# A change to a kernel

A Trainium2 kernel in Tile. Each change is traced through the code before it is run; then its result is given, and at the end why.

## The inputs

From the reference program:

~~~python
D_MODEL = 1024
BATCH = 1
SEQ = 256
DEPTH = 2
MEM_LEN = 256
POOL_WIDTH = 512
POOL_GROUPS = 4
POOL_WINDOWS = (2, 4, 8, 16)
POOL_GROUP_DIM = POOL_WIDTH // POOL_GROUPS
SGU_WIDTH = 512
SGU_GROUPS = 4
SGU_GROUP_DIM = SGU_WIDTH // SGU_GROUPS
CHUNK = 128
IN_COLS = POOL_WIDTH + 2 * SGU_WIDTH + 2 * D_MODEL
XATTN_HEADS = 4
XATTN_HEAD_DIM = D_MODEL // XATTN_HEADS
D_FF = 2816
N_EXPERTS = 8
TOP_K = 2
D_FF_EXPERT = 3584
N_DENSE = (DEPTH + 1) // 2
N_MOE = DEPTH // 2
EPS = 1e-6
kernel_name = "hybrid_pool_sgu_xattn_moe_trunk"
_drawn_inputs = setup_inputs
def setup_inputs(seed: int = 0) -> dict:
    key = jax.random.key(seed)
    ks = jax.random.split(key, 32)
    f32 = jnp.float32
    def nrm(k, shape, scale):
        return jax.random.normal(k, shape, f32) * scale
    def gain(k, shape):
        return 1.0 + 0.02 * jax.random.normal(k, shape, f32)
    return {
        "x": nrm(ks[0], (BATCH, SEQ, D_MODEL), 1.0),
        "mem": nrm(ks[1], (BATCH, MEM_LEN, D_MODEL), 1.0),
        "norm_mem": gain(ks[2], (D_MODEL,)),
        "norm_mix": gain(ks[3], (DEPTH, D_MODEL)),
        "w_in": nrm(ks[4], (DEPTH, D_MODEL, IN_COLS), D_MODEL ** -0.5),
        "pool_mix": nrm(ks[5], (DEPTH, POOL_GROUPS, POOL_GROUP_DIM, POOL_GROUP_DIM), POOL_GROUP_DIM ** -0.5),
        "pool_scale": 1.0 + 0.1 * jax.random.normal(ks[6], (DEPTH, POOL_WIDTH), f32),
        "sgu_ln_g": gain(ks[7], (DEPTH, SGU_WIDTH)),
        "sgu_ln_b": nrm(ks[8], (DEPTH, SGU_WIDTH), 0.02),
        "w_spatial": nrm(ks[9], (DEPTH, SGU_GROUPS, CHUNK, CHUNK), CHUNK ** -0.5),
        "b_spatial": 1.0 + 0.1 * jax.random.normal(ks[10], (DEPTH, SGU_GROUPS, CHUNK), f32),
        "w_branch_a": nrm(ks[11], (DEPTH, POOL_WIDTH, D_MODEL), POOL_WIDTH ** -0.5),
        "w_branch_b": nrm(ks[12], (DEPTH, SGU_WIDTH, D_MODEL), SGU_WIDTH ** -0.5),
        "w_out": nrm(ks[13], (DEPTH, D_MODEL, D_MODEL), D_MODEL ** -0.5),
        "norm_xattn": gain(ks[14], (DEPTH, D_MODEL)),
        "w_xq": nrm(ks[15], (DEPTH, D_MODEL, D_MODEL), D_MODEL ** -0.5),
        "w_xkv": nrm(ks[16], (DEPTH, D_MODEL, 2 * D_MODEL), D_MODEL ** -0.5),
        "w_xo": nrm(ks[17], (DEPTH, D_MODEL, D_MODEL), D_MODEL ** -0.5),
        "norm_ffn": gain(ks[18], (DEPTH, D_MODEL)),
        "w_ff_gu": nrm(ks[19], (N_DENSE, D_MODEL, 2 * D_FF), D_MODEL ** -0.5),
        "w_ff_down": nrm(ks[20], (N_DENSE, D_FF, D_MODEL), D_FF ** -0.5),
        "w_router": nrm(ks[21], (N_MOE, D_MODEL, N_EXPERTS), D_MODEL ** -0.5),
        "w_moe_gu": nrm(ks[22], (N_MOE, N_EXPERTS, D_MODEL, 2 * D_FF_EXPERT), D_MODEL ** -0.5),
        "w_moe_down": nrm(ks[23], (N_MOE, N_EXPERTS, D_FF_EXPERT, D_MODEL), D_FF_EXPERT ** -0.5),
        "norm_final": gain(ks[24], (D_MODEL,)),
    }
def setup_inputs(seed=0):
    import zlib
    import numpy as np
    out = dict(_drawn_inputs(seed))
    spreads = {}
    factors = {'norm_mem': 4.905,
     'sgu_ln_g': 4.553,
     'sgu_ln_b': 4.648,
     'norm_xattn': 8.0,
     'norm_final': 8.166,
     'norm_ffn': 2.996}
    for name, (base, spread) in spreads.items():
        noise = np.random.default_rng([zlib.crc32(name.encode()), seed]).standard_normal(out[name].shape)
        drawn = base * np.exp(spread * noise) if base else spread * noise
        out[name] = __import__('jax').numpy.asarray(drawn.astype(out[name].dtype))
    for name, factor in factors.items():
        out[name] = (out[name] * factor).astype(out[name].dtype)
    return out
~~~

## The kernel

This version passes the check below. Parts that the changes do not touch are left out, as marked.

~~~python
from contextlib import ExitStack
import numpy as np
import concourse.bass as bass
import concourse.tile as tile
from concourse import mybir
from concourse.bass import ds
from concourse._compat import with_exitstack
F32 = mybir.dt.float32
F32R = mybir.dt.float32r
I32 = mybir.dt.int32
U32 = mybir.dt.uint32
AF = mybir.ActivationFunctionType
ALU = mybir.AluOpType
AX = mybir.AxisListType
PSUM = bass.MemoryType.PSUM
D = 1024
T = 256
NT = 2
KB = 8
DEPTH = 2
HEADS = 4
D_FF = 2816
NE = 8
D_FE = 3584
EPS = 1e-6
WINDOWS = (2, 4, 8, 16)
BIG = 4096.0
NJ = D_FF // 256
EJ = D_FE // 512
EC = 6 * EJ
C_BAND = 0
C_FIRST = C_BAND + 512
C_OFF = C_FIRST + 512
C_END = C_OFF + 64
K_PART = 128
K_RANK = 129
K_LESS = 137
K_END = 145
S_WSP = 0
S_MIX = 512
S_END = 1024
S_LN = S_END
V_SCALE = 0
V_BSP = 4
V_END = 8
BACC = {"dynamic_dma_scratch_size": 1024}
LOOK_FIRST = 3
LOOK = 2
LOOK_PHASE = 2
SPARE = {15: "r8", 17: "w4"}
WEIGHT_BUFS = {"raw": 15, "whi": 4, "wlo": 4}
ACT_BUFS = {"w4": 2, "w2": 9, "r8": 4, "sel": 2}
SPLIT = ((0, 0), (0, 1), (1, 0))
RANK = (-1, 4, 0, 1, 5, 2, 6, 3)
NARROW = (1, 4, 6)
FEW = 4
LAST = ((0, 0, (0, 1)), (0, 1, (0, 1)), (1, 0, (0, 1)), (1, 1, (0,)), (1, 1, (1,)))
def nothing():
    pass
class Trunk:
    def __init__(self, ctx, tc, a, out):
        self.tc, self.nc, self.a, self.out = tc, tc.nc, a, out
        ep = ctx.enter_context
        self.cp = ep(tc.tile_pool(name="const", bufs=1))
        self.wp = Slots(ep(tc.tile_pool(name="weights", bufs=1)), WEIGHT_BUFS)
        self.ap = Slots(ep(tc.tile_pool(name="act", bufs=1)), ACT_BUFS)
        self.sp = ep(tc.tile_pool(name="small", bufs=4))
        self.pp = ep(tc.tile_pool(name="psum", bufs=8, space=PSUM))
        self.cst = self.cp.tile([128, K_END], F32, name="cst")
        self.x = [self.cp.tile([128, D], F32, name=f"x{t}") for t in range(NT)]
        self.pending = []
        self.fetched = None
        self.nhalf = self.cp.tile([128, NT], F32, name="nhalf")
        head = self.cp.tile([128, 128 + KB], F32, name="head")
        self.head, self.ident, self.mem_g = head, head[:, :128], head[:, 128:]
        self.scl = self.cp.tile([128, DEPTH * V_END], F32, name="scl")
        mem_r = self.cp.tile([128, NT], F32, name="mem_r")
        self.mem_r = [mem_r[:, t:t + 1] for t in range(NT)]
    def bank(self):
        return self.pp.tile([128, 512], F32, name="bank", tag="bank")
    def small(self, n, dt=F32):
        return self.sp.tile([128, n], dt, name=f"small{n}", tag=f"small{n}{dt}")
    def fetch(self, src, tag="raw"):
        if tag == "w4":
            raw = [self.ap.tile([128, 1024], F32, name="raw", tag=tag) for _ in range(2)]
            for h in range(2):
                self.fetched = self.nc.sync.dma_start(raw[h], src[:, h * 1024:(h + 1) * 1024])
            return raw
        raw = (self.wp if tag == "raw" else self.ap).tile([128, 2048], F32, name="raw", tag=tag)
        self.fetched = self.nc.sync.dma_start(raw, src)
        return [raw[:, :1024], raw[:, 1024:]]
    def half(self, r, pool=False):
        hi = self.wp.tile([128, 2, 512], F32R, name="whi")
        lo = self.wp.tile([128, 2, 512], F32R, name="wlo")
        h2 = hi.rearrange("p a b -> p (a b)")
        i = self.nc.scalar.activation(h2, r, AF.Copy)
        engine = self.nc.gpsimd if pool else self.nc.vector
        j = engine.tensor_tensor(lo.rearrange("p a b -> p (a b)"), r, h2.bitcast(F32), op=ALU.subtract)
        self.halved = i, j
        return hi, lo
    def weights(self, src):
        raw = self.fetch(src)
        return [self.half(raw[0]), self.half(raw[1])]
    def products(self, terms, first, last, late=None):
        mm = self.nc.tensor.matmul
        seen = set()
        for ps, a, w in terms:
            for v in a:
                mm(ps, v, w[0], start=first and id(ps) not in seen, stop=False)
                seen.add(id(ps))
        def low():
            left = [id(ps) for ps, _, _ in terms]
            for ps, a, w in terms:
                left.remove(id(ps))
                mm(ps, a[0], w[1], start=False, stop=last and id(ps) not in left)
        if late is None:
            low()
# ... lines 118 to 121 left out
    def split(self, hi, lo, src, engine=None):
        self.nc.scalar.activation(hi, src, AF.Copy)
        (engine or self.nc.vector).tensor_tensor(lo, src, hi.bitcast(F32), op=ALU.subtract)
    def accumulate(self, ps, lhs, halves, k0=0, first=True, last=True):
        for j, (hi, lo) in enumerate(halves):
            self.products([(ps, lhs(k0 + 2 * j + i), (hi[:, i], lo[:, i])) for i in range(2)],
                          first and j == 0, last and j == len(halves) - 1)
            if j == min(1, len(halves) - 1):
                self.flush()
        return ps
    def block(self, lhs, w, i, nchunk, ahead=None):
        stream = ahead or Stream(self, [w[c] for c in range(i * nchunk, (i + 1) * nchunk)])
        def one(t):
            return self.accumulate(self.bank(), lhs[t], stream.take(2 * nchunk))
        return [lambda: one(0), lambda: one(1)]
    def rstd(self, ms, r=None, n=1):
        v = self.small(n)
        self.nc.gpsimd.tensor_scalar_add(v, ms, EPS)
        r = self.small(n) if r is None else r
        self.nc.gpsimd.tensor_tensor(r, v, self.nhalf[:, :n], op=ALU.pow)
        return r
    def gain(self, row, g=None):
        g = self.wp.tile([128, 2048], F32, name="gain", tag="raw")[:, :D] if g is None else g
        with self.tc.issue_after(self.fetched.ins) if self.fetched else ExitStack():
            self.nc.sync.dma_start(g, bass.AP(tensor=row.tensor, offset=row.offset, ap=[[0, 128], [1, D]]))
        return g
    def rms(self, pool, x, g):
        nc = self.nc
        hn = pool.tile([128, D], F32, name="hn", tag="w4")
        ms = self.small(1)
        nc.scalar.activation(hn, x, AF.Square, scale=1.0 / 32.0, accum_out=ms)
        r = self.rstd(ms)
        nc.vector.scalar_tensor_tensor(hn, x, r, g, op0=ALU.mult, op1=ALU.mult)
        return hn
    def new_t(self, pool, tag="r8"):
        v = pool.tile([128, 2, KB, 128], F32R, name="tsplit", tag=tag)
        return v[:, 0], v[:, 1]
    def transpose_half(self, src, q, dst, scale=None):
        ps = self.bank()
        for i in range(4):
            k = 4 * q + i
            self.nc.tensor.transpose(ps[:, i * 128:(i + 1) * 128], src[:, k * 128:(k + 1) * 128], self.ident)
        h = dst[0][:, 4 * q:4 * q + 4].rearrange("p a b -> p (a b)")
        l = dst[1][:, 4 * q:4 * q + 4].rearrange("p a b -> p (a b)")
        if scale is None:
            self.split(h, l, ps)
        else:
            self.nc.scalar.activation(h, ps, AF.Copy, scale=scale)
            self.nc.vector.scalar_tensor_tensor(l, ps, scale, h.bitcast(F32), op0=ALU.mult, op1=ALU.subtract)
    def transposed(self, pool, src, tag="r8"):
        dst = self.new_t(pool, tag)
        for q in range(2):
            self.transpose_half(src, q, dst)
        return self.by_block(*dst)
    @staticmethod
    def by_block(hi, lo):
        return lambda k: (hi[:, k], lo[:, k])
    @staticmethod
    def by_cols(hi, lo, t):
        return lambda k: (hi[:, k, t * 128:(t + 1) * 128], lo[:, k, t * 128:(t + 1) * 128])
    def residual(self, ps, t, n):
        xs = self.x[t][:, n * 512:(n + 1) * 512]
        self.nc.vector.tensor_tensor(xs, xs, ps, op=ALU.add)
    def mixer_params(self, l):
        nc, a, P = self.nc, self.a, self.ap
        prm = self.wp.tile([128, 2048], F32, name="prm", tag="raw")
        nc.sync.dma_start(prm[:, :S_END], a["prm"][l])
        row = a["ln"][l]
        nc.sync.dma_start(prm[:, S_END:],
                          bass.AP(tensor=row.tensor, offset=row.offset, ap=[[0, 128], [1, 1024]]))
        wsp = P.tile([128, 4, 128], F32, name="wsp", tag="w2")
        nc.gpsimd.affine_select(wsp, prm[:, S_WSP:S_WSP + 512].rearrange("p (g t) -> p g t", g=4),
                                pattern=[[0, 4], [1, 128]], compare_op=ALU.is_ge, fill=0.0,
                                base=0, channel_multiplier=-1)
        return prm, wsp
    def mixer(self, l, h, m, ahead):
        nc, a, P = self.nc, self.a, self.ap
        w = a["w_in"][l]
        def act(ps, func, name, scale=1.0):
            s = P.tile([128, 512], F32, name=name, tag="w2")
            nc.scalar.activation(s, ps, func, scale=scale)
            return s
# ... lines 204 to 208 left out
        c = self.wp.tile([128, 2048], F32, name="bands", tag="raw")
# ... lines 210 to 226 left out
        asp = P.tile([128, 2, 4, T], F32R, name="asp", tag="r8")
# ... lines 228 to 270 left out
        last = self.block(h, w, 6, 2)
        gb.append([act(last[0](), AF.Tanh, "gate", 0.5)])
        ssp = P.tile([128, 2, 4, T], F32R, name="ssp", tag="r8")
# ... lines 274 to 283 left out
        def turn(t, q):
            if q == 0:
                mt.append(self.new_t(P))
            self.transpose_half(m[t], q, mt[t], 0.5)
# ... lines 288 to 305 left out
        def out(t, kh, ns=(0, 1), parts=(0, 1)):
            for n in ns:
                if (kh, n) not in halves:
                    halves[kh, n] = self.weights(w[2 * kh + n])
                if kh == 0:
                    ys[t, n] = self.bank()
                for i in parts:
                    self.accumulate(ys[t, n], lhs(t), halves[kh, n][i:i + 1], 4 * kh + 2 * i,
                                    kh == i == 0, kh == i == 1)
                if kh == 1 and 1 in parts:
                    self.residual(ys[t, n], t, n)
        return out
    def to_fp32_transposed(self, ps, dst, scale):
        s = self.ap.tile([128, 512], F32, name="td", tag="w2")
        self.nc.scalar.activation(s, ps, AF.Copy, scale=scale)
        def turn():
            pt = self.bank()
            for i in range(4):
                self.nc.tensor.transpose(pt[:, i * 128:(i + 1) * 128], s[:, i * 128:(i + 1) * 128], self.ident)
            self.split(*dst, pt.rearrange("p (a b) -> p a b", a=4))
        self.pending.append(turn)
    def flush(self):
        todo, self.pending = self.pending, []
        for f in todo:
            f()
    def keys(self, l, n, ahead=None, first=None):
        def one(t, f, then):
            ps = f() if first is None or t else first
            then()
            if (n, t) == (0, 0):
                self.kt = [self.wp.tile([128, KB, 256], F32R, name="kt", tag="raw") for _ in range(2)]
            self.to_fp32_transposed(ps, [k[:, 4 * n:4 * n + 4, t * 128:(t + 1) * 128] for k in self.kt], self.mem_r[t])
        fs = self.block(self.mem_t, self.a["w_xkv"][l], n, 2, ahead)
        return [lambda then=nothing: one(0, fs[0], then), lambda then=nothing: one(1, fs[1], then)]
    def values(self, l, n):
        def one(t, f, then):
            ps = f()
            then()
            if (n, t) == (0, 0):
                self.v = [self.wp.tile([128, NT, D], F32R, name="v", tag="raw") for _ in range(2)]
            hi, lo = [v[:, t, n * 512:(n + 1) * 512] for v in self.v]
            self.nc.scalar.activation(hi, ps, AF.Copy, scale=self.mem_r[t])
            self.nc.vector.scalar_tensor_tensor(lo, ps, self.mem_r[t], hi.bitcast(F32), op0=ALU.mult, op1=ALU.subtract)
        fs = self.block(self.mem_t, self.a["w_xkv"][l], 2 + n, 2)
        return [lambda then=nothing: one(0, fs[0], then), lambda then=nothing: one(1, fs[1], then)]
    def attend(self, q, hp, prs):
        nc, P = self.nc, self.ap
        s = P.tile([128, 512], F32, name="td", tag="w2")
# ... lines 354 to 358 left out
        qt = [P.tile([128, 4, 128], F32R, name="qt", tag="w2") for _ in range(2)]
# ... lines 360 to 372 left out
        pr = P.tile([128, 512], F32, name="pr", tag="w2")
# ... lines 374 to 384 left out
    def mix_values(self, hp, prs, ot):
        nc, P = self.nc, self.ap
        prt = []
        for i in range(2):
# ... lines 389 to 393 left out
            prt.append([P.tile([128, 2, T], F32R, name="prt", tag="w2") for _ in range(2)])
# ... lines 395 to 407 left out
    def attention(self, l, h, fill, ahead, rest=False):
        a, P = self.a, self.ap
        fill = list(fill)
        ot, ch, prs = [], {}, [[], []]
        def start(hp, t, f):
            ps = f()
            ch[hp, t] = self.attend(ps, hp, prs[hp])
            next(ch[hp, t])
        def step(*which):
            for c in which:
                next(ch[c])
        def filler():
            if fill:
                fill.pop(0)()
        q0 = self.block(h, a["w_xq"][l], 0, 2, ahead)
        q1 = self.block(h, a["w_xq"][l], 1, 2)
        out = self.out_proj(lambda t: self.by_cols(*ot, t), a["w_xo"][l])
        start(0, 0, q0[0])
        start(0, 1, q0[1])
        step((0, 0))
        start(1, 0, q1[0])
        step((0, 0), (0, 1))
        start(1, 1, q1[1])
        step((0, 1), (1, 0))
        ot += [P.tile([128, KB, T], F32R, name="ot", tag="r8") for _ in range(2)]
        mix = [self.mix_values(hp, prs[hp], ot) for hp in range(2)]
        filler()
        next(mix[0])
        step((1, 0), (1, 1))
        filler()
        while len(fill) > 1:
            filler()
        next(mix[0])
        step((1, 1))
        filler()
        out(0, 0)
        next(mix[1])
        out(1, 0)
        next(mix[1])
        if not rest:
            for n in range(2):
                out(0, 1, (n,))
                out(1, 1, (n,))
            return
        out(0, 1)
        return lambda *which: out(1, 1, *which)
    def gate(self, pool, g, u, n):
        s = pool.tile([128, n * 128], F32, name="sg", tag="w2")
        self.nc.scalar.activation(s, g, AF.Silu)
        self.nc.vector.tensor_tensor(s, s, u, op=ALU.mult)
        return s
    def turn(self, pool, s, n):
        ps = self.bank()
        for i in range(n):
            self.nc.tensor.transpose(ps[:, i * 128:(i + 1) * 128], s[:, i * 128:(i + 1) * 128], self.ident)
        hi = pool.tile([128, n, 128], F32R, name="hghi", tag="w2")
        lo = pool.tile([128, n, 128], F32R, name="hglo", tag="w2")
        self.split(hi.rearrange("p a b -> p (a b)"), lo.rearrange("p a b -> p (a b)"), ps[:, :n * 128])
        return hi, lo
    def dense_ffn(self, l, h, ahead):
        a, P = self.a, self.ap
        y = [[self.bank() for _ in range(2)] for _ in range(NT)]
        def down(j, hg):
            halves = self.weights(a["w_ff_down"][l // 2][j])
            for t in range(NT):
                for i, (hi, lo) in enumerate(halves):
                    self.products([(y[t][n], (hg[t][0][:, i], hg[t][1][:, i]), (hi[:, n], lo[:, n])) for n in range(2)],
                                  j == 0 and i == 0, j == NJ - 1 and i == 1)
                if j == NJ - 1:
                    for n in range(2):
                        self.residual(y[t][n], t, n)
# ... lines 479 to 490 left out
    def moe(self, l, last):
        nc, tc, a, P = self.nc, self.tc, self.a, self.ap
# ... lines 493 to 495 left out
        wg = P.tile([128, KB * NE + KB], F32, name="wr", tag="w2")
# ... lines 497 to 500 left out
        tri = P.tile([128, 2, 128], F32R, name="tri", tag="w2")
# ... lines 502 to 504 left out
        xs = [P.tile([128, D], F32, name="xs", tag="w4") for _ in range(NT)]
        g = self.gain(a["norm_ffn"][l], xs[1])
        htd = [P.tile([128, 2, D], F32R, name="htd", tag="r8") for _ in range(NT)]
        rs = P.tile([128, NT], F32, name="rs")
        rs = [rs[:, t:t + 1] for t in range(NT)]
        ms = [self.small(1) for _ in range(NT)]
        route = P.tile([128, NT, 4 * NE], F32, name="route", tag="w2")
        mx = [route[:, t, :NE] for t in range(NT)]
        ix = [P.tile([128, NE], U32, name=f"ix{t}") for t in range(NT)]
        fx = [route[:, t, NE:NE + 2] for t in range(NT)]
        oh = [route[:, t, 2 * NE:].rearrange("p (a e) -> p a e", a=2) for t in range(NT)]
        mask = [P.tile([128, NE], F32R, name=f"mask{t}") for t in range(NT)]
        table, placed = [P.tile([128, 6, NE], F32, name=n) for n in ("table", "placed")]
        pos, comb = [table[:, t] for t in range(NT)], [table[:, NT + t] for t in range(NT)]
        count = P.tile([128, 1 + NE], I32, name="count")
        base = table[:, 2 * NT + 1]
        shift = P.tile([128, 128], F32R, name="shift")
        nc.vector.tensor_scalar(shift, iota, self.cst[:, K_PART:K_PART + 1], -64.0, op0=ALU.subtract, op1=ALU.is_equal)
        hts = P.tile([128, NT, KB, 128], F32, name="ht", tag="r8")
        def scaled(t, n):
            cs = slice(n * 512, (n + 1) * 512)
            nc.vector.tensor_tensor(xs[t][:, cs], self.x[t][:, cs], g[:, cs], op=ALU.mult)
        def factor(t):
            nc.scalar.activation(htd[t][:, 0], self.x[t], AF.Square, scale=1.0 / 32.0, accum_out=ms[t])
            self.rstd(ms[t], rs[t])
        def high(t):
            nc.scalar.activation(htd[t][:, 0], xs[t], AF.Copy, scale=rs[t])
        def low(t, cs=slice(0, D)):
            nc.vector.scalar_tensor_tensor(htd[t][:, 1, cs], xs[t][:, cs], rs[t], htd[t][:, 0, cs].bitcast(F32),
                                           op0=ALU.mult, op1=ALU.subtract)
        def flip(t, q, scalar):
            ps = self.bank()
            for i in range(4):
                k = 4 * q + i
                nc.tensor.transpose(ps[:, i * 128:(i + 1) * 128], self.x[t][:, k * 128:(k + 1) * 128], self.ident)
            hq = hts[:, t, 4 * q:4 * q + 4].rearrange("p a b -> p (a b)")
            if scalar:
                nc.scalar.activation(hq, ps, AF.Copy)
            else:
                nc.vector.tensor_copy(hq, ps)
        def logits(t, ps, q):
            for k in range(4 * q, 4 * q + 4):
                nc.tensor.matmul(ps[:, :8 * NE], hts[:, t, k], wr[:, k, None, :].to_broadcast([128, 8, NE]),
                                 start=k == 0, stop=k == KB - 1)
        def top(t, ps):
            nc.vector.max(mx[t], ps[:, :NE])
            nc.vector.max_index(ix[t], mx[t], ps[:, :NE])
            nc.vector.tensor_copy(fx[t], ix[t][:, 0:2])
            nc.vector.tensor_tensor(oh[t], iota[:, None, :NE].to_broadcast([128, 2, NE]),
                                    fx[t][:, :, None].to_broadcast([128, 2, NE]), op=ALU.is_equal)
            nc.vector.tensor_tensor(mask[t], oh[t][:, 0], oh[t][:, 1], op=ALU.add)
            nc.vector.tensor_scalar(pos[t], mask[t].bitcast(F32), -BIG, BIG, op0=ALU.mult, op1=ALU.add)
        def place(t, ps):
            nc.vector.tensor_tensor(pos[t], pos[t], ps[:, :NE], op=ALU.add)
        def choose(pcol, places=(0,)):
            s = P.tile([128, len(places), 128], F32R, name="sel")
            for i, p in enumerate(places):
                if p in NARROW:
                    nc.vector.tensor_scalar(s[:, i].rearrange("p (a b) -> p a b", a=2),
                                            iota[:, None, :64].to_broadcast([128, 2, 64]), pcol[:, i:i + 1], None,
                                            op0=ALU.is_equal)
                else:
                    nc.vector.tensor_scalar(s[:, i], iota, pcol[:, i:i + 1], None, op0=ALU.is_equal)
            return s
        def spans(places):
            if places[0] in NARROW:
                return [slice(0, 64), slice(64, 192)], slice(64, 256)
            ends = [128 * i + (64 if p in NARROW else 128) for i, p in enumerate(places)]
            return [slice(128 * i, e) for i, e in enumerate(ends)], slice(0, ends[-1])
        def collect(ps, ks, t, v, sel, places=(0,)):
            w = 512 // len(ks)
            cols = spans(places)[1]
            moving = sel.rearrange("p n s -> p (n s)")[:, cols]
            for i, k in enumerate(ks):
                nc.tensor.matmul(ps[:, i * w:i * w + cols.stop - cols.start], htd[t][:, v, k * 128:(k + 1) * 128],
                                 moving, start=t == 0 and i == 0, stop=t == NT - 1 and i == len(ks) - 1)
        def gathered(ps, ks, v, xg, places=(0,)):
            p = ps.rearrange("p (k c) -> p k c", k=len(ks))
            for x, cols in zip(xg, spans(places)[0]):
                dst = x[v][:, ks[0]:ks[-1] + 1] if len(x) == 2 else x[0][:, ks[0]:ks[-1] + 1, 64 * v:64 * v + 64]
                if v == 0:
                    nc.scalar.activation(dst, p[:, :, cols], AF.Copy)
                else:
                    nc.vector.tensor_copy(dst, p[:, :, cols])
        def slot_tiles(places):
            res = []
            for p in places:
                if p in NARROW:
                    res.append([P.tile([128, KB, 128], F32R, name="xg", tag="w4")])
                else:
                    x = P.tile([128, 2, KB, 128], F32R, name="xg", tag="r8")
                    res.append([x[:, v] for v in range(2)])
            return res
        def slots(sel, n):
            ps = self.bank()
            for e in range(n):
                for t in range(NT):
                    o = (NT * e + t) * 128
                    nc.tensor.transpose(ps[:, o:o + 128], sel[t][:, e].bitcast(F32), self.ident)
            st = P.tile([128, n, T], F32R, name="selt", tag="w2")
            nc.vector.tensor_copy(st, ps[:, :n * T].rearrange("p (n t) -> p n t", n=n))
            return [st[:, e] for e in range(n)]
        def prepare(places, res):
            p0 = places[0]
            sel = [choose(placed[:, t, p0:p0 + len(places)], places) for t in range(NT)]
            yield
            yield
            xg = slot_tiles(places)
            yield from gather(sel, xg, places)
            res += zip(xg, [[st] for st in slots(sel, len(places))])
        def gather(sel, xg, places=(0,)):
            n = len(xg)
            for k in range(0, KB, 4 // n):
                ks = list(range(k, k + 4 // n))
                for v in range(2):
                    ps = self.bank()
                    for t in range(NT):
                        collect(ps, ks, t, v, sel[t], places)
                    gathered(ps, ks, v, xg, places)
                    yield
        def up(src, j, xg):
            g = self.accumulate(self.bank(), xg, self.weights(src(6 * j)) + self.weights(src(6 * j + 1)))
            u = self.accumulate(self.bank(), xg, self.weights(src(6 * j + 2)) + self.weights(src(6 * j + 3)))
            return self.gate(P, g, u, 4)
        def down(src, j, hg, y):
            halves = self.weights(src(6 * j + 4)) + self.weights(src(6 * j + 5))
            for i, (hi, lo) in enumerate(halves):
                self.products([(y[n], (hg[0][:, i], hg[1][:, i]), (hi[:, n], lo[:, n])) for n in range(2)],
                              j == 0 and i == 0, j == EJ - 1 and i == 3)
        def scatter(y, st, ccol, n, whole=False):
            ys = []
            if whole:
                st = st.bitcast(F32)
            def parts():
                for _ in range(1 if whole else 2):
                    ys.append(P.tile([128, 512], F32 if whole else F32R, name="ysplit", tag="w2"))
                if whole:
                    nc.scalar.activation(ys[0], y[n], AF.Copy)
                else:
                    self.split(ys[0], ys[1], y[n])
            def add(t):
                ps = self.bank()
                for v in range(len(ys)):
                    nc.tensor.matmul(ps, st[:, t * 128:(t + 1) * 128], ys[v], start=v == 0, stop=v == len(ys) - 1)
                x = self.x[t][:, n * 512:(n + 1) * 512]
                nc.vector.scalar_tensor_tensor(x, ps, ccol[t], x, op0=ALU.mult, op1=ALU.add)
            return [parts] + [lambda t=t: add(t) for t in range(NT)]
        def scatter_all(y, st, ccol):
            fs = [scatter(y, st, ccol, n) for n in range(2)]
            for i in range(1 + NT):
                for f in fs:
                    f[i]()
        def down_last(srcs, hg, late, y, st, ccol):
            srcs = [s.rearrange("p (i n c) -> p i n c", i=2, n=2) for s in srcs]
            raws = [self.wp.tile([128, 4, 512], F32, name="raw", tag="raw") for _ in range(2)]
            for n, c, i in LAST:
                nc.sync.dma_start(raws[n][:, 2 * c + i[0]:2 * c + i[-1] + 1], srcs[c][:, i[0]:i[-1] + 1, n])
            w = [[], []]
            def part(n, m, engine=None):
                k = len(w[n])
                hi, lo = [self.wp.tile([128, m, 512], F32R, name=v) for v in ("whi", "wlo")]
                self.split(hi, lo, raws[n][:, k:k + m], engine)
                w[n] += [(hi[:, i], lo[:, i]) for i in range(m)]
            def mul(n, *ks):
                self.products([(y[n], (hg[0][:, k], hg[1][:, k]), w[n][k]) for k in ks], False, ks[-1] == 3, late)
            fs = [scatter(y, st[0], ccol, n, n == 1) for n in range(2)]
            part(0, 2)
            part(0, 2)
            mul(0, 0, 1)
            part(1, 2)
            mul(0, 2, 3)
            part(1, 1, nc.gpsimd)
            part(1, 1)
            mul(1, 0, 1)
            fs[0][0]()
            mul(1, 2)
            mul(1, 3)
            late[0]()
            fs[0][1]()
            fs[1][0]()
            fs[0][2]()
            self.finish_squares(0)
            for f in fs[1][1:]:
                f()
            self.finish_squares(1)
            self.finish_rows()
        def gates():
# ... lines 692 to 712 left out
            more = P.tile([128, m, m], F32, name="more", tag="w2")
# ... lines 714 to 717 left out
            at = P.tile([128, m, m], F32, name="at", tag="w2")
# ... lines 719 to 721 left out
            each = P.tile([128, 6, m, m], F32, name="each", tag="w2")
            nc.vector.tensor_tensor(each, at[:, None].to_broadcast([128, 6, m, m]),
                                    table[:, :, None, 1:].to_broadcast([128, 6, m, m]), op=ALU.mult)
            nc.vector.tensor_reduce(placed[:, :, 1:], each, axis=AX.X, op=ALU.add)
            nc.vector.tensor_copy(placed[:, :, 0], table[:, :, 0])
            yield
            nc.vector.tensor_scalar(base[:, 1:], rank, float(FEW), -64.0, op0=ALU.is_ge, op1=ALU.mult)
            nc.vector.memset(base[:, :1], 0.0)
            used, most = self.small(NE), self.small(1)
            nc.vector.tensor_tensor(used, placed[:, 2 * NT], self.cst[:, K_LESS:K_LESS + NE], op=ALU.add)
            nc.vector.tensor_reduce(most, used, axis=AX.X, op=ALU.max)
            nc.vector.tensor_copy(count[:, :1], most)
            nc.vector.tensor_copy(count[:, 1:], placed[:, 2 * NT + 1])
        steps = [(p, j) for p in range(NE) for j in range(EJ)]
        order = []
        for i, (p, j) in enumerate(steps):
            order += [(p, 6 * j + c) for c in range(4)]
            if i:
                p, j = steps[i - 1]
                order += [(p, 6 * j + c) for c in (4, 5)]
        first = []
        def chunk(p, c):
            if p == 0:
                return w_moe[c]
            if not first:
                first.extend(nc.values_load(count[0:1, 1 + q:2 + q], engines=[mybir.EngineType.SP], min_val=0,
                                            max_val=(NE - 1) * EC) for q in range(1, NE))
            return w_moe[ds(first[p - 1] + c, 1)].rearrange("a p c -> p (a c)")
        with tc.manual_schedule(engines={mybir.EngineType.DVE, mybir.EngineType.Activation}):
            feed = Stream(self, [lambda o=o: chunk(*o) for o in order], LOOK_FIRST, spare=SPARE, tail=True)
            scaled(0, 0)
            scaled(0, 1)
            factor(0)
            last((0,))
            flip(0, 0, True)
            flip(0, 1, False)
# ... lines 758 to 760 left out
            feed.take(2, True)
            last((1,), (0,))
            lg = [self.bank() for _ in range(NT)]
            logits(0, lg[0], 0)
            logits(0, lg[0], 1)
            top(0, lg[0])
            last((1,), (1,))
            flip(1, 0, True)
            pp = [self.bank() for _ in range(NT)]
# ... lines 770 to 772 left out
            flip(1, 1, True)
            sel = [choose(pos[0][:, 0:1])]
            scaled(1, 1)
            low(0)
# ... lines 777 to 780 left out
            for k, v, ps in bank[:3]:
                collect(ps, range(k, k + 4), 0, v, sel[0])
            top(1, lg[1])
            feed.take(3, True)
            nc.tensor.matmul(pp[1][:, :NE], tri, mask[1], start=False, stop=True)
            for k, v, ps in bank[3:]:
                collect(ps, range(k, k + 4), 0, v, sel[0])
            place(1, pp[1])
            sel.append(choose(pos[1][:, 0:1]))
            high(1)
            xg = slot_tiles((0,))
# ... lines 792 to 809 left out
        with tc.If(n > 128):
            for _ in self.finish_start():
                pass
            with tc.For_i(0, NE, 1) as e:
                src = lambda i: w_moe[ds(e * EC + i, 1)].rearrange("a p c -> p (a c)")
                for more in range(2):
                    pc, cc = [], []
                    for t in range(NT):
# ... lines 818 to 823 left out
                        nc.vector.tensor_copy(c1, comb[t][:, ds(e, 1)])
                        pc.append(p1)
                        cc.append(c1)
                    sel = [choose(p) for p in pc]
                    st = slots(sel, 1)[0]
                    xg = slot_tiles((0,))
                    for _ in gather(sel, xg):
                        pass
                    xg = self.by_block(*xg[0])
                    y = [self.bank() for _ in range(2)]
                    for j in range(EJ):
                        down(src, j, self.turn(P, up(src, j, xg), 4), y)
                    scatter_all(y, st, cc)
# ... lines 837 to 839 left out
    def experts(self, feed, steps, xg, st, prepare, scatter, gate, placed, shift, down_last, end):
        P, nc = self.ap, self.nc
        nxt = [(xg, [])]
        nxt_st = nxt[0][1]
        aside = [lambda: nxt_st.extend(st())]
        late = []
        def work(terms, first, last, late=None):
            hi, lo = feed.next()
            self.products([t(hi, lo) for t in terms], first, last, late)
            if aside:
                f = aside[0]
                if callable(f):
                    aside.pop(0)()
                elif next(f, self) is self:
                    aside.pop(0)
        def project(ps, x, then=nothing):
            for i in range(4):
                work([lambda hi, lo, k=k: (ps, [v[:, 2 * i + k] for v in x], (hi[:, k], lo[:, k])) for k in range(2)],
                     i == 0, i == 3)
                if i == 1:
                    then()
            return ps
        def down(j, hg, y, part, late=None):
            for i in part:
                work([lambda hi, lo, n=n: (y[n], [v[:, i] for v in hg], (hi[:, n], lo[:, n])) for n in range(2)],
                     j == 0 and i == 0, j == EJ - 1 and i == 3, late)
        def folding(ps):
            low = P.tile([128, 512], F32R, name="fold", tag="w2")
            nc.scalar.activation(low, ps, AF.Copy)
            return lambda: nc.tensor.matmul(ps, shift, low, start=False, stop=True, skip_group_check=True)
        def wide(s, hg):
            hg += self.turn(P, s, 4)
        def narrow(s, hg):
            ps = self.bank()
            for i in range(4):
                nc.tensor.transpose(ps[:, i * 128:(i + 1) * 128], s[:, i * 128:(i + 1) * 128], self.ident)
            both = P.tile([128, 4, 128], F32R, name="hg", tag="w2")
            p = ps.rearrange("p (a b) -> p a b", a=4)
            self.split(both[:, :, :64], both[:, :, 64:], p[:, :, :64])
            hg.append(both)
        last = None
        for e, j in steps:
            few = e in NARROW
            if j == 0:
                cur = nxt.pop(0)
                feed.look = LOOK if e else LOOK_FIRST
            x = cur[0]
            s = P.tile([128, 512], F32, name="sg", tag="w2")
            hg = []
            g = project(self.bank(), x)
            if few:
                fold = folding(g)
                def folded(g=g, s=s, fold=fold):
                    fold()
                    nc.scalar.activation(s, g, AF.Silu)
                u = project(self.bank(), x, folded)
                fold = folding(u)
            else:
                nc.scalar.activation(s, g, AF.Silu)
                u = project(self.bank(), x)
                nc.vector.tensor_tensor(s, s, u, op=ALU.mult)
            if last:
                down(*last, range(0, 2))
                if few:
                    fold()
                    nc.vector.tensor_tensor(s, s, u, op=ALU.mult)
                else:
                    wide(s, hg)
                down(*last, range(2, 4), late if (e, j) == (NE - 1, EJ - 1) else None)
                if few:
                    narrow(s, hg)
            else:
                aside += [nothing] * 2 + [lambda s=s, hg=hg: wide(s, hg)]
            if j == 0:
                if last:
                    aside += self.scattering(scatter, *ends)
                y = [self.bank() for _ in range(2)]
                ends = y, cur[1], [placed[:, NT + t, e:e + 1] for t in range(NT)]
            if (e, j) == (0, 1):
                aside.append(gate)
            if j == (2 if e else 4) and e % 2 == 0 and e + 1 < NE:
                aside.append(prepare(range(e + 1, min(e + 3, NE)), nxt))
            if (e, j) == (NE - 1, 2):
                aside.append(self.finish_start())
            last = j, hg, y
        down_last(end(), hg, late, *ends)
    def scattering(self, scatter, y, st, ccol):
        fs = [scatter(y, st[0], ccol, n) for n in range(2)]
        res = [fs[0][0], fs[1][0]]
        for f in fs[0][1:] + fs[1][1:]:
            res += [f, nothing, nothing]
        return res
    def finish_start(self):
        nc, P = self.nc, self.ap
        self.g = P.tile([128, D], F32, name="gain", tag="w4")
        row = P.tile([1, D], F32, name="row", tag="w4")
        nc.sync.dma_start(row, self.a["norm_final"].rearrange("(a d) -> a d", a=1))
        ones = P.tile([1, 128], F32R, name="ones", tag="sel")
        nc.vector.tensor_scalar(ones, self.cst[0:1, :128], 0.0, None, op0=ALU.is_ge)
        xg = P.tile([128, NT, D], F32, name="xg", tag="r8")
        self.xg = [xg[:, t] for t in range(NT)]
        self.ms = [self.small(NT) for _ in range(2)]
        yield
        for n in range(2):
            cs = slice(n * 512, (n + 1) * 512)
            hi, lo = [P.tile([1, 512], F32R, name="grow", tag="w2") for _ in range(2)]
            self.split(hi, lo, row[:, cs], nc.gpsimd)
            yield
            yield
            ps = self.bank()
            nc.tensor.matmul(ps, ones, hi, start=True, stop=False)
            nc.tensor.matmul(ps, ones, lo, start=False, stop=True)
            nc.scalar.activation(self.g[:, cs], ps, AF.Copy)
            yield
    def finish_squares(self, n):
        nc = self.nc
        cs = slice(n * 512, (n + 1) * 512)
        for t in range(NT):
            sq = self.ap.tile([128, 512], F32, name="sq", tag="w2")
            nc.scalar.activation(sq, self.x[t][:, cs], AF.Square, scale=1.0 / 32.0, accum_out=self.ms[n][:, t:t + 1])
            if n == 0:
                nc.gpsimd.tensor_tensor(self.xg[t][:, cs], self.x[t][:, cs], self.g[:, cs], op=ALU.mult)
# ... lines 962 to 975 left out
    def run(self):
        self.nc.vector.memset(self.nhalf, -0.5)
        self.layers()
    def load(self):
        nc, a, P = self.nc, self.a, self.ap
        nc.sync.dma_start(self.head, a["head"])
        mem = P.tile([128, NT, D], F32, name="mem", tag="r8")
        mg = P.tile([128, NT, D], F32, name="mg", tag="r8")
        ms = [mem[:, t] for t in range(NT)]
        nc.sync.dma_start(ms[0], a["mem"][:128])
        raw = self.wp.tile([128, 2048], F32, name="raw", tag="raw")
        raw = [[raw[:, :1024], raw[:, 1024:]]]
# ... lines 988 to 993 left out
        def factor(t):
            v = self.small(1)
            nc.scalar.activation(mg[:, t], ms[t], AF.Square, scale=1.0 / 32.0, accum_out=v)
            self.rstd(v, self.mem_r[t])
        def turn(t, q):
            ps = self.bank()
            for i in range(4):
                k = 4 * q + i
                nc.tensor.transpose(ps[:, i * 128:(i + 1) * 128], ms[t][:, k * 128:(k + 1) * 128], self.ident)
            f = mg[:, t, q * 512:(q + 1) * 512]
            nc.vector.tensor_tensor(f.rearrange("p (a b) -> p a b", a=4), ps.rearrange("p (a b) -> p a b", a=4),
                                    self.mem_g[:, 4 * q:4 * q + 4, None].to_broadcast([128, 4, 128]), op=ALU.mult)
            h, l = [d[:, 4 * q:4 * q + 4].rearrange("p a b -> p (a b)") for d in dst[t]]
            return lambda: self.split(h, l, f)
        with self.tc.manual_schedule(engines={mybir.EngineType.DVE, mybir.EngineType.Activation}):
            factor(0)
            fs = [turn(0, 0), turn(0, 1)]
            fs[0]()
            halves = [self.half(raw[0][0])]
            fs[1]()
            halves.append(self.half(raw[0][1]))
            ps = self.accumulate(self.bank(), self.mem_t[0], halves, 0, True, False)
            factor(1)
            halves.append(self.half(raw[1][0]))
            halves.append(self.half(raw[1][1]))
            fs = [turn(1, 0), turn(1, 1)]
            fs[0]()
# ... lines 1021 to 1025 left out
    def normed(self, row, fill, ahead=None):
        g = self.gain(row)
        hn = [self.rms(self.ap, x, g) for x in self.x]
        res = []
        with ExitStack() as order:
            def split_ahead():
                ahead.take(LOOK_PHASE)
                for i in self.halved:
                    order.enter_context(self.tc.issue_after(i.ins))
            for t in range(NT):
                if t < len(fill):
                    fill[t](split_ahead if t == len(fill) - 1 and ahead else nothing)
                res.append(self.transposed(self.ap, hn[t]))
        return res, hn
    def layers(self):
        nc, a = self.nc, self.a
# ... lines 1042 to 1046 left out
        def ahead(w):
            return Stream(self, [w[0], w[1]])
# ... lines 1049 to 1052 left out
        h, _ = self.normed(a["norm_xattn"][0], k[0, 1], s)
        self.attention(0, h, v[0, 0] + v[0, 1], s)
        s = ahead(a["w_ff_gu"][0])
        h, _ = self.normed(a["norm_ffn"][0], k[1, 0], s)
        self.dense_ffn(0, h, s)
        s = ahead(a["w_in"][1])
        h, m = self.normed(a["norm_mix"][1], k[1, 1], s)
        self.mixer(1, h, m, s)
        s = ahead(a["w_xq"][1])
        h, _ = self.normed(a["norm_xattn"][1], v[1, 0], s)
        self.moe(1, self.attention(1, h, v[1, 1], s, True))
class Stream:
    def __init__(self, trunk=None, chunks=(), look=0, got=(), spare={}, tail=False):
        self.trunk, self.got, self.raw = trunk, list(got), None
        self.look, self.tail, self.used = look, tail, 0
        self.todo = [(c, h, spare.get(i, "raw")) for i, c in enumerate(chunks) for h in range(2)]
    def take(self, n, pool=False):
        while len(self.got) < n:
            src, h, tag = self.todo.pop(0)
            if h == 0:
                self.raw = self.trunk.fetch(src() if callable(src) else src, tag)
            self.got.append(self.trunk.half(self.raw[h], pool or self.tail and not self.todo))
        return self.got[:n]
    def next(self):
        self.used += 1
        ahead = min(self.used + self.look, len(self.got) + len(self.todo))
        return self.take(ahead)[self.used - 1]
class Slots:
    def __init__(self, pool, bufs):
        self.pool, self.bufs = pool, bufs
    def tile(self, shape, dt, name=None, tag=None):
        return self.pool.tile(shape, dt, name=name, tag=tag or name, bufs=self.bufs.get(tag or name, 1))
@with_exitstack
def trunk_kernel(ctx: ExitStack, tc: tile.TileContext, a, out: bass.AP):
    Trunk(ctx, tc, a, out).run()
def _moving(w):
    k, n = w.shape
    return w.reshape(k // 512, 4, 128, n // 512, 512).transpose(3, 0, 2, 1, 4).reshape(-1, 128, 2048)
def _moving_k(w):
    k, n = w.shape
    return w.reshape(k // 512, 4, 128, n // 512, 512).transpose(0, 3, 2, 1, 4).reshape(-1, 128, 2048)
def _rows(w):
    return w.reshape(w.shape[0] // 256, 2, 128, D).transpose(0, 2, 1, 3).reshape(-1, 128, 2048)
def _bands():
    c = np.zeros((128, C_END), np.float32)
    t = np.arange(T)
    for g, w in enumerate(WINDOWS):
        lag = t[None, :] - t[:, None]
        band = np.where((lag >= 0) & (lag < w), np.float32(1.0) / np.minimum(t + 1, w).astype(np.float32)[None, :],
                        np.float32(0.0))
        band = (band - np.eye(T)).astype(np.float32)
        c[:, C_BAND + g * 128:C_BAND + (g + 1) * 128] = band[128:, 128:]
        c[:, C_FIRST + g * 128:C_FIRST + (g + 1) * 128] = band[:128, :128]
        c[:, C_OFF + g * 16:C_OFF + (g + 1) * 16] = band[:128, 128:144]
    return c
def _counts():
    i = np.arange(128, dtype=np.float32)
    less = [64.0 if p in NARROW else 0.0 for p in range(NE)]
    row = np.concatenate([i, [0.0], RANK, less]).astype(np.float32)
    c = np.tile(row, (128, 1))
    c[:, K_PART] = i
    return c
def _layout(i):
    i = {k: np.asarray(v) for k, v in i.items()}
    r = {"x": i["x"][0], "mem": i["mem"][0], "cst": _counts(), "bands": _bands(), "norm_final": i["norm_final"],
         "head": np.concatenate([np.eye(128, dtype=np.float32), i["norm_mem"].reshape(KB, 128).T], axis=1)}
    for n in ("norm_mix", "norm_xattn", "norm_ffn"):
        r[n] = i[n]
# ... lines 1121 to 1148 left out
def kernel(**inputs):
# ... lines 1150 to 1153 left out
    for name, arr in _layout(inputs).items():
        arrays[f"in_{name}"] = arr
        aps[name] = nc.dram_tensor(f"in_{name}", arr.shape, mybir.dt.from_np(arr.dtype), kind="ExternalInput").ap()
    out = nc.dram_tensor("out", (T, D), F32, kind="ExternalOutput").ap()
# ... lines 1158 to 1162 left out
~~~

## The check

Each version is built for the chip and then run in the instruction-level simulator with its race detector on. The run must end, and the outputs must be finite and agree with the reference within bounds. A version can fail by a data race, a semaphore race, a deadlock, NaN or inf, wrong values, a read of memory that it has not written, or a refusal by the build. The simulator fills memory that was never written with NaN and refuses most reads of bytes that still belong to an earlier tile. Tile gives a tile its slot at its first write; tiles of one tag take their slots in the order in which the code first writes them, while other ready work may be reordered; a deadlock over slots is found when the kernel is built.

## Change 1, to the kernel above

~~~diff
--- before.py
+++ after.py
@@ -47,13 +47,15 @@
 LOOK_FIRST = 3
 LOOK = 2
 LOOK_PHASE = 2
-SPARE = {15: "r8", 17: "w4"}
-WEIGHT_BUFS = {"raw": 15, "whi": 4, "wlo": 4}
-ACT_BUFS = {"w4": 2, "w2": 9, "r8": 4, "sel": 2}
+SPARE = {14: "r8"}
+WEIGHT_BUFS = {"raw": 14, "whi": 4, "wlo": 4}
+ACT_BUFS = {"w4": 3, "w2": 11, "r8": 4, "sel": 2}
 SPLIT = ((0, 0), (0, 1), (1, 0))
-RANK = (-1, 4, 0, 1, 5, 2, 6, 3)
-NARROW = (1, 4, 6)
+RANK = (-1, 4, 0, 5, 1, 6, 2, 3)
+NARROW = (1, 3, 5)
 FEW = 4
+LAG = 3
+AHEAD = {(0, 0): (1,), (0, 4): (2, 3), (2, 3): (4, 5), (4, 3): (6, 7)}
 LAST = ((0, 0, (0, 1)), (0, 1, (0, 1)), (1, 0, (0, 1)), (1, 1, (0,)), (1, 1, (1,)))
 def nothing():
     pass
@@ -567,7 +569,7 @@
                     nc.vector.tensor_scalar(s[:, i], iota, pcol[:, i:i + 1], None, op0=ALU.is_equal)
             return s
         def spans(places):
-            if places[0] in NARROW:
+            if places[0] in NARROW and len(places) > 1:
                 return [slice(0, 64), slice(64, 192)], slice(64, 256)
             ends = [128 * i + (64 if p in NARROW else 128) for i, p in enumerate(places)]
             return [slice(128 * i, e) for i, e in enumerate(ends)], slice(0, ends[-1])
@@ -591,6 +593,8 @@
             for p in places:
                 if p in NARROW:
                     res.append([P.tile([128, KB, 128], F32R, name="xg", tag="w4")])
+                elif p == NE - 1:
+                    res.append([P.tile([128, KB, 128], F32R, name="xg", tag="w4") for _ in range(2)])
                 else:
                     x = P.tile([128, 2, KB, 128], F32R, name="xg", tag="r8")
                     res.append([x[:, v] for v in range(2)])
@@ -732,7 +736,7 @@
             nc.vector.tensor_reduce(most, used, axis=AX.X, op=ALU.max)
             nc.vector.tensor_copy(count[:, :1], most)
             nc.vector.tensor_copy(count[:, 1:], placed[:, 2 * NT + 1])
-        steps = [(p, j) for p in range(NE) for j in range(EJ)]
+        steps = braided()
         order = []
         for i, (p, j) in enumerate(steps):
             order += [(p, 6 * j + c) for c in range(4)]
@@ -877,13 +881,14 @@
             p = ps.rearrange("p (a b) -> p a b", a=4)
             self.split(both[:, :, :64], both[:, :, 64:], p[:, :, :64])
             hg.append(both)
-        last = None
+        last, held, done = None, {}, None
         for e, j in steps:
             few = e in NARROW
             if j == 0:
-                cur = nxt.pop(0)
+                x, back = nxt.pop(0)
+                held[e] = x, [], (back, [placed[:, NT + t, e:e + 1] for t in range(NT)])
                 feed.look = LOOK if e else LOOK_FIRST
-            x = cur[0]
+            x, y, ends = held[e]
             s = P.tile([128, 512], F32, name="sg", tag="w2")
             hg = []
             g = project(self.bank(), x)
@@ -910,19 +915,19 @@
                     narrow(s, hg)
             else:
                 aside += [nothing] * 2 + [lambda s=s, hg=hg: wide(s, hg)]
+            if done:
+                aside += self.scattering(scatter, *done)
+            done = (y, *ends) if j == EJ - 1 else None
             if j == 0:
-                if last:
-                    aside += self.scattering(scatter, *ends)
-                y = [self.bank() for _ in range(2)]
-                ends = y, cur[1], [placed[:, NT + t, e:e + 1] for t in range(NT)]
-            if (e, j) == (0, 1):
+                y += [self.bank() for _ in range(2)]
+            if (e, j) == (0, 0):
                 aside.append(gate)
-            if j == (2 if e else 4) and e % 2 == 0 and e + 1 < NE:
-                aside.append(prepare(range(e + 1, min(e + 3, NE)), nxt))
+            if (e, j) in AHEAD:
+                aside.append(prepare(AHEAD[e, j], nxt))
             if (e, j) == (NE - 1, 2):
                 aside.append(self.finish_start())
             last = j, hg, y
-        down_last(end(), hg, late, *ends)
+        down_last(end(), hg, late, *done)
     def scattering(self, scatter, y, st, ccol):
         fs = [scatter(y, st[0], ccol, n) for n in range(2)]
         res = [fs[0][0], fs[1][0]]
@@ -1061,6 +1066,12 @@
         s = ahead(a["w_xq"][1])
         h, _ = self.normed(a["norm_xattn"][1], v[1, 0], s)
         self.moe(1, self.attention(1, h, v[1, 1], s, True))
+def braided():
+    a, b, rest = [[(p, j) for p in ps for j in range(EJ)] for ps in ((0, 2, 4), (1, 3, 5), (6, 7))]
+    res = a[:LAG]
+    for i in range(len(b)):
+        res += [b[i]] + a[i + LAG:i + LAG + 1]
+    return res + rest
 class Stream:
     def __init__(self, trunk=None, chunks=(), look=0, got=(), spare={}, tail=False):
         self.trunk, self.got, self.raw = trunk, list(got), None
~~~

### Trace

1. The diff, hunk by hunk.
 - Constants: `SPARE` becomes `{14: "r8"}`. "raw" goes 15 to 14 slots, "w4" 2 to 3, "w2" 9 to 11. `RANK` and `NARROW` are permuted. `LAG` and `AHEAD` are new.
 - `spans`: the narrow-first layout now needs more than one place.
 - `slot_tiles`: place 7 takes two "w4" tiles instead of one "r8" tile.
 - `steps = braided()` replaces the place-major order.
 - `experts`: state per place sits in `held`; scatter is queued after a place's last step; y banks are made at j == 0; `gate` moves to (0,0); `prepare` is driven by `AHEAD`.
 - `braided` is added.

2. Space. One raw slot is 2048*4 = 8192 bytes per partition. One w4 slot is 1024*4 = 4096, and two w2 slots are 2*2048 = 4096. The change is -8192+4096+4096 = 0. The constants keep their shapes. The total is unchanged.

3. `braided`, with EJ = 3584/512 = 7. List a = (0,0..6),(2,0..6),(4,0..6), 21 entries; b is the same length over 1, 3, 5. res = (0,0),(0,1),(0,2), then b[i], a[i+3]: (1,0),(0,3),(1,1),(0,4),(1,2),(0,5),(1,3),(0,6),(1,4),(2,0),(1,5),(2,1),(1,6),(2,2),(3,0),(2,3),(3,1),(2,4),(3,2),(2,5),(3,3),(2,6),(3,4),(4,0),(3,5),(4,1),(3,6),(4,2),(5,0),(4,3),(5,1),...,(4,6) at i=17, b[17]=(5,3) before it, then (5,4),(5,5),(5,6) alone, since `a[i + LAG:i + LAG + 1]` is empty from i=18. Then (6,0..6),(7,0..6). All 56 steps occur once, and the last is (7,6).

4. Does the weight order match the consumption? `order` appends (p,6j..6j+3) for step i, then chunks 4, 5 of `steps[i - 1]`. The loop projects g and u (8 half chunks), then runs `down(*last, ...)` for 4 halves with `last = j, hg, y`. `last` is the preceding step in the braid, and it carries its own y. The final step's down chunks are absent from `order` and go through `end()`. Matches. `chunk(p, c)` uses `first[p - 1] + c`, and `values_load` happens at the first p != 0, which now arises earlier.

5. When is that first p=1 chunk fetched, relative to `count` being written? `count` is written in the tail of `gates()`. Place 1 chunks begin at order index: step 0 gives 4, step 1 gives 4+2, step 2 gives 4+2, total 16; then (1,0) at indices 16..19. `SPARE` applies to index 14 (raw pool of 14 plus one extra in r8). The first fetch needing a register is index 16; in the previous version it was far later.
 `Stream.next` pulls with `look` 3 halves, so index 16 (half 32) is requested in program order when used + 3 > 32, that is used = 30. By step (0,0): 8 halves; (0,1): 8+4 = 12, cumulative 20; (0,2): 12, cumulative 32. So used = 30 lies in step (0,2)'s down.
 `aside` begins with st, then after (0,0) project `[nothing]*2 + wide`, then `gate`, then `prepare((1,))`. One aside entry pops per `work`. The st entry pops at work 1. Works 2-8 find `aside` empty; after work 8 (step 0) come nothing, nothing, wide, gate, prepare. Works 9, 10 pop nothing, 11 pops wide, and gate starts at 12.
 `elif next(f, self) is self` needs a generator, but the entry must not be callable to get there. Whether `gate` is a generator object sits in unprinted lines and the argument name matches earlier use. The printed `gates` yields at least once; more yields may be in left-out lines. `count` is traced in its last resumed section.

6. Does `gates` finish by work 30? It starts at work 12 and takes at most as many works as it has yields plus one. Then prepare for (1,) must finish, or at least have appended to `nxt`, before `nxt.pop(0)` at step (1,0), which comes after work 32. prepare yields: 2, then gather with n=1: k over range(0,8,4) = 2 values, 2 versions, giving 4 yields. Resumptions: 1 (choose), 2 (nothing), 3 (slot_tiles and gather 1), 4, 5, 6 (fourth), 7 (append and StopIteration). So 7 works, since the exhaustion resumption itself runs `res += ...`. Works 12..32 are 21 works; gates may use 14. Gates spans about 26 left-out/printed lines, with lines 692-712, 714-717, 719-721 left out; 14 yields in some 45 lines is unlikely. For the count: by work 30 of the fetch, gates has works 12..30 and `work` calls `feed.next()` before the aside, so it must end by work 29: 18 resumptions. Fits.
 In the earlier version `gate` was queued at (0,1) and `prepare` at (0,4), which says nothing about the count. The lines left out inside gates cannot be resolved but leave a wide margin.

7. Does `prepare((1,))` with a single narrow place work? `choose` gives s [128,1,128] with both 64-wide halves equal for narrow. `spans((1,))`: the new test fails, ends = [64], giving slices [0:64], cols 0:64. `collect`: w = 512/4 = 128, output `ps[:, i*128 : i*128+64]`. Columns 64..127 of each block stay unwritten, and `gathered` reads `p[:, :, 0:64]` only. `len(x)` is 1, so dst = `x[0][:, ks, 64*v:64*v+64]`. Both v fill the 128 columns. `slots(sel, 1)` transposes the full 128 columns, duplicating the rows as the folded layout wants.
 With start only on i == 0: `start=t == 0 and i == 0` clears the bank's bits, and later ks overwrite on clear bits, then t=1 accumulates. Consistent.

8. `prepare((2,3))`: place 2 wide, 3 narrow. spans: ends = [128, 192]; slices [0:128],[128:192]; cols 0:192; w = 256. xg(2) is r8, xg(3) is w4. (4,5) is the same. (6,7): neither is narrow, ends = [128,256], cols 0:256. Place 7: two w4 tiles each [128,KB,128], len 2, `x[v][:, ks...]` fits. `project` uses `v[:, 2*i+k] for v in x`, and the narrow x has one entry. The narrow-first branch is now dead.

9. Rank: `RANK = (-1,4,0,5,1,6,2,3)` and `NARROW = (1,3,5)`, FEW 4: places 1, 3, 5 have ranks 4, 5, 6; wide ones have 0..3. `K_LESS` follows NARROW. Place 0 is an extra, fixed expert 0 (w_moe[c]), and ranks 0..6 are distinct. `base` uses `rank` >= FEW with -64. Consistent.

10. PSUM banks: 8 slots under one tag, first written in code order. Two y pairs are alive now: 4 banks held by places 0 and 1. Up projections g and u add 2, and turn, scatter or gather 1 more. In the former order one y pair was alive, two at the boundary. Now at the (2,0) region: y(0) finishes with `down` of (0,6), done inside step (1,4); done for place 0 is set at the end of step (0,6), so scattering is appended at step (1,4), after its down. y(2) banks are allocated at (2,0), the next step. y(0) must be scattered by then, or 6 y banks are held.
 The aside queue there: scattering is 2 + 3*4 = 14 entries, popped from (2,0) works. In (2,0), g and u are banks 5th and 6th besides y0(2), y1(2) = 6 before; `y +=` happens at code end of step (2,0), after 12 works. Parts (y reads) pop at works 1 and 2 of (2,0) if nothing else is queued. Thus y(0) is read and freed early; later adds take a bank each.
 `y +=` slots are bound at first write, during the down in step (1,5). Fine. At (1,4) itself the holdings are 4 y, g, u, and a turn bank: 7.

11. The order of the PSUM release: tag slots rotate or come from free slots. During (2,0): y(0) 2, y(1) 2, g, u = 6, plus narrow/wide turn 1, plus scatter add 1. Maximum 8 at once, and each temporary is released by a DVE or ACT op already in the code before it. A later allocation likely finds a slot.

12. Is `done` right around a boundary? For narrow (1,6): its successor in the braid is (2,2), whose downs finish y(1); then scattering is appended. (3,0) follows and allocates y(3) after its 12 works. For (4,6): successor (5,4). For (5,6): successor (6,0); scattering is appended after the down and y(6) is allocated then. For (6,6): successor (7,0). For (7,6): `done` after the loop is place 7, passed to `down_last`. `done` is checked before it is reassigned. Correct. A 14-entry scatter against 12 works per step: place 0's runs from (2,0) into (1,5).

13. Does prepare((4,5)) finish before (4,0)? It is queued after (2,3). Steps after it up to (4,0): (3,1),(2,4),(3,2),(2,5),(3,3),(2,6),(3,4) = 7*12 = 84 works. Queue ahead: place 1's scatter is queued at (2,2): 14 entries, consumed 12 in (3,0), 2 in (2,3). prepare with n=2 takes 3 + 8 = 11 resumptions. Fine. prepare((2,3)) is queued at (0,4); steps (1,2),(0,5),(1,3),(0,6),(1,4) = 60 works. prepare((6,7)) is queued at (4,3), with ample room.

14. w4 slots, 3 of them. Users in the loop: xg(1), xg(3), xg(5), two for place 7, then `finish_start` gain and row. Before: xs two tiles (w4); g uses xs[1]. xs[0], xs[1] are last read by `low` and `high`, before the loop. xg(1) takes one, and xg(3) is allocated at about (1,2) while xg(1) lives: two. xg(5) is written around (3,1)/(2,4); xg(1) finished at (1,6). Then xg(7): prepared around (5,1)..(4,4), while xg(5) is live to (5,6) and xg(3) ended at (3,6): free 2. Fits exactly 3.
 finish_start at (7,2): gain and row w4 need 2 slots while xg(7) holds 2 until (7,6)'s up projection; xg(5) freed 1. That gives 1 free slot for two tiles. `self.g` is allocated by the tile call first, but slots come at first write: `row` is written first by the DMA (takes the free slot). `self.g` is first written by `nc.scalar.activation(self.g[:, cs], ps, AF.Copy)` in the Activation queue, and needs a slot freed by xg(7), last read by u of (7,6).

15. Does that close a cycle? The activation sits in the ACT program order, fixed by `manual_schedule`. It is traced a few works after (7,2), about step (7,3). Its slot comes only when row or xg(7) is released. row is read by both `self.split(hi, lo, row[:, cs], nc.gpsimd)`, the second of which is traced after the first g write; its first operation is `nc.scalar.activation(hi, src, AF.Copy)` on ACT, behind the g write in ACT order. xg(7)'s last reader is the (7,6) matmuls, which need weights from `half`, whose `activation(h2, r, AF.Copy)` is on ACT, after the g write. So the g write waits on xg(7) or row, and both wait on later ACT work: a cycle.

16. Check the count of w4 holders again. Place 7 indeed draws `for _ in range(2)` under "w4". `Stream.fetch` with "w4" is no longer in `SPARE`. Does narrow xg(5) release help? It yields the single third slot, which row takes. ACT_BUFS "w4" is 3, so holders needed are xg(7) hi, xg(7) lo, row, g = 4 > 3. In the earlier version place 7 used r8, with w4 = 2 for gain and row only (xg(6), narrow, was done), so it fitted.

17. r8 briefly: xg(0), xg(2), xg(4), xg(6) and the spare fetch of index 14, plus htd and hts earlier; finish_start's xg takes one r8. Four slots; no deeper trouble seen. The w4 finding stands regardless.

18. Weighing: the slot cycle in step 15 is certain on any schedule that keeps ACT in traced order, which `manual_schedule` fixes; slots are assigned at build, so the build should report a deadlock. The sole other doubt is the unseen part of `gates`, which is milder. The forecast is that the build finds a deadlock over "w4" slots at `finish_start`.

Verdict before the run: it deadlocks (chance of passing: 7 in 100).

### Result

The version deadlocked.

~~~text
DeadlockException: Deadlock detected!
Tile gain_13232 (needed by I-13279, InstActivation from kernel.py::957) is waiting for a slot of tag 'w4' of pool 'act' (bufs=3); all of that tag's slots are held by row_13233, xg_10447, xg_10448.
Tile raw_13627 (needed by I-13628, InstDMACopy from kernel.py::92) is waiting for a slot of tag 'raw' (without tag= or offset=, a tile's tag is its name) of pool 'weights' (bufs=14); all of that tag's slots are held by raw_13282, raw_13308, raw_13335, raw_13366, raw_13390, raw_13412, raw_13436, raw_13458, raw_13481, raw_13512, raw_13536, raw_13558, raw_13582, raw_13604.
If the tiles on a line above must be live at the same time, raise bufs= for their tag or give some of them another tag.
  line 1169, in kernel: with tile.TileContext(nc) as tc:
~~~

## Trying a fix

Step 15 of the trace found this cycle, with step 16's count: gain_13232, first written by ACT at line 957, is refused a w4 slot because row_13233 and place 7's xg_10447 and xg_10448 fill all three. The full "raw" ring follows from that stall.

~~~diff
--- before.py
+++ after.py
@@ -937,5 +937,5 @@
     def finish_start(self):
         nc, P = self.nc, self.ap
-        self.g = P.tile([128, D], F32, name="gain", tag="w4")
+        self.g = P.tile([128, D], F32, name="gain", tag="r8")
         row = P.tile([1, D], F32, name="row", tag="w4")
         nc.sync.dma_start(row, self.a["norm_final"].rearrange("(a d) -> a d", a=1))
~~~

Place 7's two tiles and row then fill "w4" exactly. In "r8" the two htd tiles stay live, places 4 and 6 are over, so gain and the final xg make four. The branch for n > 128 holds both htd, gain and one place tile; its final xg is likely first written after the loop. No space is added. The main risk is a fault hidden behind this one, such as the left-out part of gates delaying count. Chance of passing: 83 in 100.

The patched version deadlocked.

~~~text
DeadlockException: Deadlock detected!
Tile xg_13986 (needed by I-13951, BassTileLoopBlock from kernel.py::817) is waiting for a slot of tag 'r8' of pool 'act' (bufs=4); only 3 of that tag's slots are held (by gain_13927, htd_5325, htd_5326), but this control-flow block can't start until as many are free as its body uses.
If the tiles on a line above must be live at the same time, raise bufs= for their tag or give some of them another tag.
  line 1169, in kernel: with tile.TileContext(nc) as tc:
~~~

### A second try, on top of the first

The first cause holds and its fault is gone: the main path now schedules, and the new message comes from the loop at line 817. The patch fell short because finish_start has a second caller. Under tc.If(n > 128) it runs before tc.For_i, so gain_13927 occupies an "r8" slot beside htd_5325 and htd_5326. One of four is free, but the loop can start only when its body's slots are free. That body calls slot_tiles((0,)) in each of two passes of more, and place 0 draws "r8" each time: two tiles, one slot. In this branch gain never needed to leave "w4", since place 7's tiles are finished and row and gain use two of three. The repair gives finish_start a tag: "r8" for the call from experts, "w4" for the branch. Dropping the body to one tile would rewrite the loop instead.

~~~diff
--- before.py
+++ after.py
@@ -926,5 +926,5 @@
                 aside.append(prepare(AHEAD[e, j], nxt))
             if (e, j) == (NE - 1, 2):
-                aside.append(self.finish_start())
+                aside.append(self.finish_start("r8"))
             last = j, hg, y
         down_last(end(), hg, late, *done)
@@ -935,7 +935,7 @@
             res += [f, nothing, nothing]
         return res
-    def finish_start(self):
+    def finish_start(self, tag="w4"):
         nc, P = self.nc, self.ap
-        self.g = P.tile([128, D], F32, name="gain", tag="r8")
+        self.g = P.tile([128, D], F32, name="gain", tag=tag)
         row = P.tile([1, D], F32, name="row", tag="w4")
         nc.sync.dma_start(row, self.a["norm_final"].rearrange("(a d) -> a d", a=1))
~~~

The main path keeps the placement that has just scheduled. In the branch "r8" holds only the two htd tiles, leaving the two slots its body needs, as before the change; "w4" has three slots for row and gain. The message names no other tag. Risk remains in what the build has not reached: the values, and whether the left-out part of gates writes count before the earlier register load. Chance of passing: 87 in 100.

The patched version passed the check.

The pass confirms that the main path and the n > 128 branch build with their two tags, and that values and early `gates` hold in the check; it was not run on a chip. The patch cures the fault and gives up no part of the change, only an "r8" slot late in the main path. The first forecast's "one place tile" is false: `for more in range(2)` makes two. Its "likely" final xg rested on left-out lines. The lines that set `n` are left out too, so the text does not show whether the check's inputs enter the n > 128 branch; the pass shows for certain only that it builds.

## Why change 1 failed

By the rule shown in the build's messages, a tile's first write waits while every slot of its tag is held; on a queue kept in traced order, no later work of that queue can then free one. Before the change, place 7 drew "r8", so from `finish_start` on only `gain` and `row` wanted "w4". The second rule, as the build's message puts it: a loop block can't start until as many slots are free as its body uses, here two of "r8" for its two place tiles.

On a chip. The build stops while the instructions are being ordered, so no program exists and nothing reaches a chip.

The trace in hindsight. Steps 14 to 16 decided it. Step 1 is false in "`RANK` and `NARROW` are permuted": `RANK` is a permutation, but `NARROW` goes from (1, 4, 6) to (1, 3, 5), two members replaced. Three slips change nothing: step 6's "about 26" lines of `gates`, since the ranges it lists are 28 lines by themselves; step 16's `Stream.fetch`, since `fetch` belongs to `Trunk`; and step 17's "earlier" for `htd`, which `collect` still reads in the gather for places 6 and 7 and in the n > 128 branch. Steps 5 and 6 rested on left-out lines of `gates`, and step 15's `manual_schedule` on a call to `experts` that is not printed. The patched version keeps the early `gates` and the braided order, so its pass in the simulator settles the doubts of steps 5 and 6 there, along with the banks of steps 10 and 11. No step counted the slots of the n > 128 branch; the change alone left them sufficient, and the first patch did not.

To carry over. When a change moves a tile to another tag, list every tile of that tag that is still held at the moved tile's first write or is first written before its last reader, in every caller and loop body. Check that no write that waits for a slot stands, on a queue kept in order, ahead of the work that must free one, and that each loop finds enough slots free at its start, as here two of "r8" for its body's two place tiles.
